# Two-layer hybrid encoder with top-k sparse attention, retention, gating and feed-forward

A Trainium2 kernel in Tile, and a series of changes to it. Each change is traced through the code, then its result is given.

The kernel runs `d["layers"]` encoder layers over nine tiles of 128 rows, where tile `DEC` = 4 holds the decode rows and the other eight the prompt. Activations are kept transposed in `xg1` and `xg2` as a float32r high part and a low part, weight slabs are split the same way by `load_slab`, and `mm3` makes its products from three matmuls into a PSUM tile from `bank`, whose tiles all share the tag `ps1`. Each layer scores keys, finds top-k thresholds with the generators of `searches`, which `advance` steps through during the retention passes, then runs the sparse attention (`look`, `gather`), the output projection with its layer norm and the feed-forward with its own. `run` holds back the second half of each work unit by `lag` units, one by default, and `fill` slips output-projection bursts into the attention of the last four prompt tiles. Tile derives the semaphore waits from the order in which the code reads and writes each tile.

## The inputs

The reference program's inputs, by name, type and shape:

~~~text
x_prompt: float32 [1, 1024, 1024]
x_sample: float32 [8, 16, 1024]
cache_b_k: float32 [2, 8, 256, 64]
cache_b_v: float32 [2, 8, 256, 64]
cache_b_kidx: float32 [2, 8, 256, 32]
state_ret: float32 [2, 8, 6, 64, 64]
state_ffn_conv: float32 [2, 8, 2, 2816]
w_in: float32 [2, 1024, 2856]
a_ln_g: float32 [2, 256]
a_ln_b: float32 [2, 256]
a_ws: float32 [2, 4, 128, 128]
a_bs: float32 [2, 4, 128]
c_gn_g: float32 [2, 384]
w_out: float32 [2, 1024, 1024]
ln1_g: float32 [2, 1024]
ln1_b: float32 [2, 1024]
w_gate: float32 [2, 1024, 2816]
w_up: float32 [2, 1024, 2816]
conv_w: float32 [2, 3, 2816]
conv_b: float32 [2, 2816]
w_down: float32 [2, 2816, 1024]
ln2_g: float32 [2, 1024]
ln2_b: float32 [2, 1024]
~~~

## The kernel

This version passes the check below. Parts that the changes do not touch are left out, as marked.

~~~python
import math
from contextlib import ExitStack
import numpy as np
import concourse.bass as bass
import concourse.tile as tile
from concourse import mybir
from concourse._compat import with_exitstack
F32 = mybir.dt.float32
F32R = mybir.dt.float32r
BF = mybir.dt.bfloat16
F16 = mybir.dt.float16
I32 = mybir.dt.int32
AF = mybir.ActivationFunctionType
ALU = mybir.AluOpType
AX = mybir.AxisListType
PSUM = bass.MemoryType.PSUM
P = 128
D = 1024
KC = 8
NP = 8
NT = 9
DEC = 4
G1 = [0, 1, 2, 3, 4]
G2 = [5, 6, 7, 8]
NF = 22
DEPTH = 2
SLABP = 150
LOWP = 1500
SETS = ((2, 3, 8), (4, 7), (5, 6))
ALPHA = (2 * DEPTH) ** 0.25
EPS = 1e-5
BIG = float(2.0 ** 100)
LOW = -3.0e38
TOPK = 256
TOPK_S = 68
SELT = list(range(2, NP))
FG = [(0, 2), (2, 4), (6, 4), (10, 4), (14, 4), (18, 4)]
def pt(i):
    return i if i < 4 else i + 1
@with_exitstack
def hybrid_encoder(ctx: ExitStack, tc: tile.TileContext, d: dict):
    nc = tc.nc
    ctx.enter_context(nc.allow_low_precision(reason="float32r parts of exact splits"))
    def pool(name, bufs=1, space=None, st=None, right=False):
        kw = dict(name=name, bufs=bufs)
        if space is not None:
            kw["space"] = space
        kw["reuse_waits"] = "tile"
        if right:
            kw["side"] = "right"
        return (st or ctx).enter_context(tc.tile_pool(**kw))
# ... lines 52 to 56 left out
    dramp = ctx.enter_context(tc.tile_pool(name="dramp", bufs=1, space=bass.MemoryType.DRAM))
    ident = cp.tile([P, P], F32, name="ident")
    mhalf = cp.tile([P, 40], F32, name="mhalf")
    nc.vector.memset(mhalf, -0.5)
    tm = cp.tile([P, P], F32, name="tm")
    bm = cp.tile([P, P], F32, name="bm")
    identb = cp.tile([P, P], BF, name="identb")
    xd = dramp.tile([NT, P, D], F32, name="xd")
    def bank(name):
        return ps1.tile([P, 512], F32, tag="ps1", name=name)
    def bcast_rows(ap1d, n):
        return bass.AP(tensor=ap1d.tensor, offset=ap1d.offset, ap=[[0, P], [1, n]])
    def load_slab(src, eng):
        n = src.shape[-1]
        h = slabp.tile([P, 2368], F32R, tag="sh", name="slab_h")[:, :n]
        l = slabp.tile([P, 2368], F32R, tag="sl", name="slab_l")[:, :n]
        for c in range(2):
            s = slice(c * n // 2, (c + 1) * n // 2)
            raw = rawp.tile([P, 1184], F32, tag="raw", name="raw")[:, :n // 2]
            nc.sync.dma_start(raw, src[:, s])
            if eng is nc.vector:
                nc.scalar.copy(h[:, s], raw)
                eng.tensor_tensor(l[:, s], raw, h[:, s].bitcast(F32), ALU.subtract)
            else:
                with tc.high_priority(offset=-SLABP):
                    for e in range(2):
                        r = slice(e * n // 4, (e + 1) * n // 4)
                        t = slice(s.start + r.start, s.start + r.stop)
                        nc.scalar.copy(h[:, t], raw[:, r])
                        eng.tensor_tensor(l[:, t], raw[:, r], h[:, t].bitcast(F32), ALU.subtract)
        return h, l
    plan = []
    for L in range(d["layers"]):
        plan.append((d["w_v"][L], nc.vector if L == 0 else nc.gpsimd))
        plan += [(d["w_s"][L, s], nc.gpsimd) for s in (1, 8, 2, 3, 4, 5, 6, 7, 9, 10)]
        plan += [(d["w_o"][L, s], nc.vector) for s in (0, 1, 2, 3)] * 2
        for _ in range(2):
            nxt = 0
            for g, (f0, nf) in enumerate(FG):
# ... lines 96 to 100 left out
    def next_slab(src):
        i = next_slab.i
        assert plan[i][0].offset == src.offset and plan[i][0].tensor.name == src.tensor.name
        while len(loaded) < min(len(plan), i + 2):
            loaded.append(load_slab(*plan[len(loaded)]))
        next_slab.i += 1
        out, loaded[i] = loaded[i], None
        return out
    next_slab.i = 0
    late = []
    def run(units, lag=1):
        for a, b in units:
            a()
            late.append(b)
            while len(late) > lag:
                late.pop(0)()
    def flush():
        while late:
            late.pop(0)()
    def mm3(out, lh, ll, rh, rl, first, last):
        nc.tensor.matmul(out, lh, rh, start=first, stop=False)
        nc.tensor.matmul(out, lh, rl, start=False, stop=False)
        nc.tensor.matmul(out, ll, rh, start=False, stop=last)
    def proj(out, xt, h, l, n):
        hv = h.rearrange("p (k n) -> p k n", k=KC)
        lv = l.rearrange("p (k n) -> p k n", k=KC)
        for k in range(KC):
            mm3(out, xt[:, 0, k, :], xt[:, 1, k, :], hv[:, k, :], lv[:, k, :], k == 0, k == KC - 1)
    xg1 = xgp.tile([P, 2, KC, 640], F32R, name="xg1")
    xg2 = xgp.tile([P, 2, KC, 512], F32R, name="xg2")
    xts = [xg1[:, :, :, P * j:P * j + P] for j in G1] + [xg2[:, :, :, P * (j - 5):P * (j - 5) + P] for j in G2]
    def put_hl(xt, k0, n, src):
        nc.scalar.copy(xt[:, 0, k0:k0 + n, :], src)
        nc.vector.tensor_tensor(xt[:, 1, k0:k0 + n, :], src,
                                xt[:, 0, k0:k0 + n, :].bitcast(F32), ALU.subtract)
    def transpose_into(xt, src):
        for c in range(2):
            b = bank("trx")
            bv = b.rearrange("p (k t) -> p k t", k=4)
            for k in range(4):
                nc.tensor.transpose(bv[:, k, :], src[:, (4 * c + k) * P:(4 * c + k + 1) * P], ident)
            put_hl(xt, 4 * c, 4, bv)
    def rstd_of(dst, var):
        n = dst.shape[-1]
        nc.vector.tensor_scalar(dst, var, EPS, None, op0=ALU.add)
        nc.gpsimd.tensor_tensor(dst, dst, mhalf[:dst.shape[0], :n], ALU.pow)
    def layer_norm_row(r, g, b, sp, eng):
        st = sp.tile([P, 2, 6], F32, tag="bnst", name="bnst", bufs=2)
        mv = sp.tile([P, 2], F32, tag="bnmv", name="bnmv", bufs=2)
        sc = sp.tile([P, 2], F32, tag="bnsc", name="bnsc", bufs=2)
        for c in range(2):
            nc.vector.bn_stats(st[:, c, :], r[:, c * 512:(c + 1) * 512])
        nc.vector.bn_aggr(mv, st)
        rstd_of(sc[:, 0:1], mv[:, 1:2])
        nc.vector.scalar_tensor_tensor(sc[:, 1:2], mv[:, 0:1], -1.0, sc[:, 0:1], op0=ALU.mult, op1=ALU.mult)
        nc.scalar.activation(r, r, AF.Identity, bias=sc[:, 1:2], scale=sc[:, 0:1])
        eng.tensor_tensor(r, r, g, ALU.mult)
        eng.tensor_tensor(r, r, b, ALU.add)
    pending = {}
    st0 = ExitStack()
    ip0 = pool("ip0", 4, st=st0, right=True)
    xins = {}
    def first_load(j, eng):
        xins[j] = ip0.tile([P, D], F32, name="xin")
        eng.dma_start(xins[j], d["x"][j])
    def first_input(j):
        transpose_into(xts[j], xins.pop(j))
        if j + 4 < NT:
            first_load(j + 4, nc.sync)
    for j in range(NT):
        pending[j] = (lambda j=j: first_input(j))
    def ready(j):
        f = pending.pop(j, None)
        if f is not None:
            f()
# ... lines 176 to 185 left out
    for L in range(d["layers"]):
        last_layer = L == d["layers"] - 1
        mixd = dramp.tile([NT, P, 640], F32, name=f"mixd{L}")
# ... lines 189 to 192 left out
        for i in SELT:
            sc[i] = scp.tile([P, P * (i + 1)], F32, name=f"sc{i}")
        sc[8] = scp.tile([P, 384], F32, name="sc8")
        wsc = scp.tile([P, NT, 8], F32, name="wsc")
        cand, cnt, thr, xin_, rej = [], [], [], [], []
        for q, tl in enumerate(SETS):
            n = len(tl)
            cand.append(scp.tile([P, n], I32, name=f"cand{q}"))
            cnt.append(scp.tile([P, n], F32, name=f"cnt{q}"))
            thr.append(scp.tile([P, n], F32, name=f"thr{q}"))
            xin_.append(scp.tile([P, n], I32, name=f"xin{q}"))
            rej.append(scp.tile([P, n], F32, name=f"rej{q}"))
        spare = scp.tile([P, 1024], F32, name="spare")
        junkv = spare[:, 0:512].bitcast(BF)
        junka = spare[:, 512:1024].bitcast(BF)
        thx = [scp.tile([P, len(tl)], F32, name=f"thx{q}") for q, tl in enumerate(SETS)]
        lmg = scp.tile([P, NT], F32, name="lmg")
        need = scp.tile([P, NT], F32, name="need")
        both = scp.tile([P, 512], F32, name="both")
# ... lines 212 to 215 left out
        vbuf = vp.tile([P, NT, 256], F32, name="vbuf")
# ... lines 217 to 223 left out
        kis = ip.tile([P, NP, P], F32R, name="kis", bufs=1)
        kflat = kis.rearrange("p i t -> p (i t)")
        kin = ip.tile([P, P], F32R, name="kin", bufs=1)
        tsel = ip.tile([P, P], F32, name="tsel", bufs=1)
        nc.sync.dma_start(tsel, d["c_tsel"])
        mask8 = ip.tile([P, 8], F32, name="mask8", bufs=1)
        nc.sync.dma_start(mask8, d["c_mask8"])
        selw = ip.tile([P, 240], F32, name="selw", bufs=1)
        nc.sync.dma_start(selw, d["c_selw"])
        own = ip.tile([P, P], F32, name="own", bufs=1)
# ... lines 234 to 238 left out
        def a_v(j):
# ... lines 240 to 246 left out
            kif = ip.tile([P, 32], F32, name="kif")
# ... lines 248 to 250 left out
            ks = ip.tile([P, 4, 32], F32R, name="ks", bufs=3)
# ... lines 252 to 255 left out
        def a_turn(j):
            ks = hold.pop(("ks", j))
            kt = bank("kt")
            nc.tensor.transpose(kt[:, :P], ks.rearrange("p a e -> p (a e)").bitcast(F32), ident)
            dst = kin if j == DEC else kis[:, j if j < 4 else j - 1, :]
            nc.scalar.copy(dst, kt[:, :P])
        def a_norm(j0, n):
            ng = 4 * n
            vv = vbuf[:, j0:j0 + n, :].rearrange("p j (g e) -> p (j g) e", e=64)
            s1 = ap_.tile([P, 12], F32, name="s1")[:, :ng]
# ... lines 266 to 270 left out
            s2 = ap_.tile([P, 12], F32, name="s2")[:, :ng]
# ... lines 272 to 278 left out
        def idx_proj(j):
            qs = None
            if j >= 2:
                pq = bank("pq")
                proj(pq[:, :256], xts[j], *sq_, 256)
                qs = ip.tile([P, 8, 2, 2, 32], F32R, name="qs", bufs=1)
                pqv = pq[:, :256].rearrange("p (h e) -> p h e", h=8)[:, :, None, :].to_broadcast([P, 8, 2, 32])
                nc.scalar.copy(qs[:, :, :, 0, :], pqv)
                nc.vector.tensor_tensor(qs[:, :, :, 1, :], pqv, qs[:, :, :, 0, :].bitcast(F32), ALU.subtract)
            hold[j] = qs
        def idx_turn(j):
# ... lines 290 to 292 left out
            if j == DEC:
                qT = ip.tile([P, 8, P], F32R, name="qTd", bufs=1)
            else:
                qT = ip.tile([P, 8, P], F32R, name="qT", bufs=2)
# ... lines 297 to 307 left out
        def halves(w):
            return (1, w) if w <= 512 else (2, w // 2)
        def score(i, h0, h1):
# ... lines 311 to 313 left out
            for h in range(h0, h1):
                for a in range(nh):
# ... lines 316 to 318 left out
                    rl = ip.tile([P, 512], F32, name="rl", bufs=3)
# ... lines 320 to 328 left out
        def decode_weights():
            wm = ip.tile([P, 8, 8], F32, name="wm", bufs=1)
            nc.vector.tensor_tensor(wm, mask8[:, :, None].to_broadcast([P, 8, 8]),
                                    wsc[:, None, DEC, :].to_broadcast([P, 8, 8]), ALU.mult)
            pw = bank("pw")
            nc.tensor.matmul(pw[:, :64], tsel, wm.rearrange("p b h -> p (b h)"), start=True, stop=True)
            wm2 = ip.tile([P, 8, 8], F32, name="wm2", bufs=1)
            nc.vector.tensor_tensor(wm2, pw[:, :64].rearrange("p (b h) -> p b h", b=8),
                                    mask8[:, None, :].to_broadcast([P, 8, 8]), ALU.mult)
            wht = ip.tile([P, 8], F32, name="wht", bufs=1)
            nc.vector.tensor_reduce(wht, wm2, AX.X, ALU.add)
            dq["w"] = wht
        def decode_score(b):
            rk = ip.tile([P, 256], F32, name="rk")
            for q in range(4):
                nc.sync.dma_start(rk[32 * q:32 * q + 32], d["ckiT"][L, :, b * 256:(b + 1) * 256])
            kch = ip.tile([P, 256], F32R, name="kch", bufs=1)
            kic = ip.tile([P, 256], F32R, name="kic")
# ... lines 347 to 353 left out
            rl = ip.tile([P, 384], F32, name="rld", bufs=1)
            nc.vector.tensor_scalar(rl[:, :384], lg[:, :384], 0.0, wht[:, b:b + 1], op0=ALU.max, op1=ALU.mult)
            dq["rl", b] = rl
        def decode_sum(b):
            if b == 0:
                dq["acc"] = bank("accs")
            acc = dq["acc"]
            nc.tensor.matmul(acc[:, :384], selw[:, 112 - 16 * b:240 - 16 * b], dq.pop(("rl", b))[:, :384], start=b == 0, stop=b == 7)
            if b == 7:
                nc.scalar.copy(sc[8][:, :256], acc[:, :256])
                nc.vector.tensor_tensor(sc[8][:, 256:384], acc[:, 256:384], own, ALU.mult)
                nc.vector.tensor_scalar(own, own, -LOW, LOW, op0=ALU.mult, op1=ALU.add)
                nc.vector.tensor_tensor(sc[8][:, 256:384], sc[8][:, 256:384], own, ALU.add)
        def a_u(j):
            pu = bank("pu")
            proj(pu[:, :256], xts[j], *su, 256)
            u = up.tile([P, 256], F32, name="u")
            nc.scalar.activation(u, pu[:, :256], AF.Gelu_apprx_tanh)
            hold["u", j] = u
        def a_gate(j):
# ... lines 374 to 379 left out
            ma = up.tile([P, 256], F32, name="ma")
# ... lines 381 to 385 left out
        def nop():
            pass
# ... lines 388 to 390 left out
            def dec_unit(b=b):
                if b > 0:
                    decode_sum(b - 1)
                if b < 8:
                    decode_score(b)
            fills.insert(3 + 2 * b, dec_unit)
        fills.reverse()
        def with_fill(f, n):
            def g():
                f()
                for _ in range(n):
                    if fills:
                        fills.pop()()
            return g
# ... lines 405 to 416 left out
        wst = up.tile([P, 2, 4, P], F32, name="wst", bufs=1)
        nc.sync.dma_start(wst, d["a_wsT"][L])
        ab = up.tile([P, 2, 4], F32, name="ab", bufs=1)
# ... lines 420 to 431 left out
        def kof(i):
            return TOPK_S if i == 8 else TOPK
        def count_lt(q, c, i):
            w = sc[i].shape[1]
            nc.vector.tensor_scalar(junkv[:, :w], sc[i], cand[q][:, c:c + 1].bitcast(F32), None,
                                    op0=ALU.is_lt, op1=ALU.add, accum_out=cnt[q][:, c:c + 1])
        def sum_sign(dst, q, c, i):
            w = sc[i].shape[1]
            nc.scalar.activation(junka[:, :w], sc[i], AF.Sign, bias=cand[q][:, c:c + 1].bitcast(F32), scale=-1.0,
                                 accum_out=dst)
        def search(q):
# ... lines 443 to 449 left out
            for b in range(31, -1, -1):
# ... lines 451 to 459 left out
                else:
                    nc.vector.tensor_scalar(xin_[q], rej[q], float(1 << b), float(1 << (b - 1)) if b else 0.0,
                                            op0=ALU.mult, op1=ALU.add)
                    nc.vector.tensor_tensor(cand[q], cand[q], xin_[q], ALU.bitwise_xor)
                yield
            if signs:
                nc.vector.tensor_copy(xin_[q], cand[q])
                nc.vector.tensor_scalar(cand[q], cand[q], 0x7FFFFFFF, None, op0=ALU.bitwise_and)
                nc.vector.scalar_tensor_tensor(cand[q].bitcast(F32), cand[q].bitcast(F32), 1.25 * 2.0 ** -24, xin_[q].bitcast(F32),
                                               op0=ALU.mult, op1=ALU.add)
                for c, i in enumerate(tl):
                    count_lt(q, c, i)
# ... lines 472 to 475 left out
        def select(q, c, dst, pre, eq):
            i = SETS[q][c]
            w = sc[i].shape[1]
            T = cand[q][:, c:c + 1].bitcast(F32)
            sum_sign(lmg[:, i:i + 1], q, c, i)
            nc.vector.tensor_scalar(eq, sc[i], T, None, op0=ALU.is_equal)
            nc.vector.tensor_tensor_scan(pre, eq, eq, 0.0, op0=ALU.add, op1=ALU.max)
            nc.vector.tensor_tensor(need[:, i:i + 1], lmg[:, i:i + 1], pre[:, w - 1:w], ALU.add)
            nc.vector.tensor_scalar(need[:, i:i + 1], need[:, i:i + 1], 0.5, kof(i) - 0.5 * w, op0=ALU.mult, op1=ALU.add)
            nc.vector.scalar_tensor_tensor(eq, pre, need[:, i:i + 1], eq, op0=ALU.is_le, op1=ALU.mult)
            nc.vector.scalar_tensor_tensor(eq, sc[i], T, eq, op0=ALU.is_gt, op1=ALU.add)
            nc.vector.tensor_scalar(dst, eq, -1.0, BIG, op0=ALU.add, op1=ALU.mult)
            bias[i] = dst
        def searches():
            gens = [search(q) for q in range(len(SETS))]
            while gens:
                for g in list(gens):
                    if next(g, 0) is not None:
                        gens.remove(g)
                    yield
            for c, i in enumerate(SETS[0]):
                w = sc[i].shape[1]
                select(0, c, sc[i].bitcast(BF)[:, :w], prel[:, :w], eql[:, :w])
                yield
        todo_search = searches()
        n_search = 2 * 33 + 33 + 2 + 3
        def advance():
            advance.due += n_search / 60.0
            while advance.due >= 1.0:
                advance.due -= 1.0
                with tc.high_priority(offset=-LOWP):
                    next(todo_search, 0)
        advance.due = 0.0
        lay_c = ExitStack()
        c1 = pool(f"c1_{L}", 1, st=lay_c)
        cw = pool(f"cw{L}", 2, st=lay_c)
        cosb = c1.tile([P, NT, 32], F32, name="cosb")
        nc.sync.dma_start(cosb, d["c_cos"])
        sinb = c1.tile([P, NT, 2, 32], F32, name="sinb")
        nc.sync.dma_start(sinb, d["c_sin"])
        decp = c1.tile([P, 2, 3, 4], F32, name="decp")
        nc.sync.dma_start(decp, d["c_dec"])
        gch = c1.tile([P, 2, 3], F32, name="gch")
        nc.sync.dma_start(gch, d["c_gch"])
        mask4 = c1.tile([P, 4, P], F32, name="mask4")
        nc.sync.dma_start(mask4, d["c_mask4"])
        m8 = c1.tile([P, 8], F32, name="m8")
        nc.sync.dma_start(m8, d["c_mask8"])
        gng = c1.tile([P, 384], F32, name="gng")
        nc.sync.dma_start(gng, bcast_rows(d["c_gn_g"][L], 384))
        nc.gpsimd.tensor_scalar(gng, gng, 0.5, None, op0=ALU.mult)
        qbd = c1.tile([P, NT, 2, P], F32, name="qbd")
        nc.gpsimd.memset(qbd[0:64, :, 1, :], 0.0)
        nc.gpsimd.memset(qbd[64:128, :, 0, :], 0.0)
        kdT = c1.tile([P, NT, P], F32, name="kdT")
        kd = c1.tile([P, NT, P], F32, name="kd")
        yb = c1.tile([P, NT, P], F32, name="yb")
        sg = c1.tile([P, NT, P], F32, name="sg")
        sqc = c1.tile([P, 5, P], F32, name="sqc")
        qdd = c1.tile([P, 2, P], F32, name="qdd")
        def c_qk(p, j, slab):
# ... lines 537 to 539 left out
            t1 = cw.tile([P, 4, 2, 32], F32, name="t1")
# ... lines 541 to 543 left out
            t2 = cw.tile([P, 4, 2, 32], F32, name="t2")
            for a in range(2):
                nc.vector.tensor_tensor(t2[:, :, a, :], pv4[:, :, 1 - a, :],
                                        sinb[:, j, a:a + 1, :].to_broadcast([P, 4, 32]), ALU.mult)
            nc.vector.tensor_tensor(t1, t1, t2, ALU.add)
            dj = 1 if j == DEC else 0
            t1v = t1.rearrange("p b a e -> p b (a e)")
            qd = cw.tile([P, 2, 64], F32, name="qd", bufs=4)
            eng = nc.vector if j < 4 else nc.gpsimd
            eng.tensor_tensor(qd, t1v[:, 0:2, :],
                                    decp[:, dj, p, 0:2, None].to_broadcast([P, 2, 64]), ALU.mult)
            kdj = kd[:, j, :].rearrange("p (h e) -> p h e", h=2)
            eng.tensor_tensor(kdj, t1v[:, 2:4, :],
                                    decp[:, dj, p, 2:4, None].to_broadcast([P, 2, 64]), ALU.mult)
            hold["qd"] = qd
        def c_turn(p, j, qd_of):
            qd = qd_of[j]
            tb = bank("trc")
            nc.tensor.transpose(tb[:, 0:P], qd.rearrange("p h e -> p (h e)"), ident)
            nc.tensor.transpose(tb[:, P:2 * P], kd[:, j, :], ident)
            nc.scalar.copy(qbd[0:64, j, 0, :], tb[0:64, 0:P])
            nc.scalar.copy(qbd[64:128, j, 1, :], tb[64:128, 0:P])
            nc.scalar.copy(kdT[:, j, :], tb[:, P:2 * P])
            if j == DEC:
                for h in range(2):
                    dup = cw.tile([P, 2, 64], F32, name="dup")
                    nc.gpsimd.tensor_copy(dup, qd[:, h:h + 1, :].to_broadcast([P, 2, 64]))
                    tb2 = bank("trd")
                    nc.tensor.transpose(tb2[:, :P], dup.rearrange("p a e -> p (a e)"), ident)
                    nc.scalar.copy(qdd[:, h, :], tb2[:, :P])
                    qm = cw.tile([P, 4, P], F32, name="qm")
                    nc.gpsimd.tensor_tensor(qm, qdd[:, h:h + 1, :].to_broadcast([P, 4, P]), mask4, ALU.mult)
                    hold["qm", h] = qm
        def c_vg(p, j, slab, st):
            pss = bank("pss")
            nc.tensor.matmul(pss[:, :256], kdT[:, j, :], qbd[:, j].rearrange("p h t -> p (h t)"), start=True, stop=True)
            pv = bank("pvg")
            proj(pv[:, :256], xts[j], *slab, 256)
            pm = cw.tile([P, 2, P], F32, name="pm")
# ... lines 583 to 585 left out
            v = cw.tile([P, P], F32, name="vc")
            nc.scalar.copy(v, pv[:, 0:P])
            th = cw.tile([P, P], F32, name="th")
            nc.scalar.activation(th, pv[:, P:2 * P], AF.Tanh, scale=0.5)
            nc.vector.scalar_tensor_tensor(sg[:, j, :], th, 1.0, pv[:, P:2 * P], op0=ALU.add, op1=ALU.mult)
            st[j] = (pm, v)
            if j == DEC:
                for h in range(2):
                    vx = cw.tile([P, 8, 64], F32, name="vx")
# ... lines 595 to 597 left out
        def c_out(p, j, st):
            pm, v = st.pop(j)
            py = bank("py")
            R = st.get("R")
            if j != DEC:
                pkv = bank("pkv")
                for h in range(2):
                    hs = slice(64 * h, 64 * h + 64)
                    nc.tensor.matmul(pkv[hs, 0:64], kd[:, j, hs], v[:, hs], start=True, stop=True)
                    nc.tensor.matmul(py[:, hs], pm[:, h, :], v[:, hs], start=True, stop=R is None)
                    if R is not None:
                        nc.tensor.matmul(py[:, hs], qbd[:, j, h, :], R, start=False, stop=True)
                nc.scalar.copy(yb[:, j, :], py[:, :P])
                Rn = cw.tile([P, 64], F32, name="Rn")
                if R is not None:
                    nc.vector.tensor_tensor(Rn, pkv[:, 0:64], R, ALU.add)
                nc.vector.tensor_scalar(Rn, Rn if R is not None else pkv[:, 0:64], gch[:, 0, p:p + 1], None, op0=ALU.mult)
                st["R"] = Rn
                if j == NT - 1:
                    nc.sync.dma_start(d["o_ret_p"][L, p], Rn)
            else:
                pso = bank("pso")
                for h in range(2):
                    hs = slice(64 * h, 64 * h + 64)
                    nc.tensor.matmul(py[:, hs], pm[:, h, :], v[:, hs], start=True, stop=False)
                    r0, qm, vx = hold.pop(("r0", h)), hold.pop(("qm", h)), hold.pop(("vx", h))
                    for b in range(4):
                        nc.tensor.matmul(py[:, hs], qm[:, b, :], r0[:, b, :], start=False, stop=b == 3)
                    nc.tensor.matmul(pso[hs, :], kd[:, j, hs], vx.rearrange("p b e -> p (b e)"), start=True, stop=True)
                nc.scalar.copy(yb[:, j, :], py[:, :P])
                ru = hold.pop("ru")
                nc.vector.tensor_tensor(ru, pso, ru, ALU.add)
                nc.vector.tensor_scalar(ru, ru, gch[:, 1, p:p + 1], None, op0=ALU.mult)
                nc.sync.dma_start(d["o_ret_s"][L, p], ru)
        def c_norm(p, j0, n):
            yj = yb[:, j0:j0 + n, :]
            sj = sg[:, j0:j0 + n, :]
            yv = yj.rearrange("p j (h e) -> p (j h) e", h=2)
            s1 = cw.tile([P, 10], F32, name="cs1")[:, :2 * n]
            s2 = cw.tile([P, 10], F32, name="cs2")[:, :2 * n]
            sqv = sqc[:, :n, :].rearrange("p j (h e) -> p (j h) e", h=2)
            def mean():
                nc.vector.tensor_reduce(s1, yv, AX.X, ALU.add)
                nc.vector.tensor_scalar(s1, s1, 1.0 / 64, None, op0=ALU.mult)
                nc.gpsimd.tensor_tensor(yv, yv, s1[:, :, None].to_broadcast([P, 2 * n, 64]), ALU.subtract)
            def var():
                nc.scalar.activation(sqv, yv, AF.Square)
                nc.vector.tensor_reduce(s2, sqv, AX.X, ALU.add)
                nc.vector.tensor_scalar(s2, s2, 1.0 / 64, None, op0=ALU.mult)
                rstd_of(s2, s2)
            def scale():
                nc.gpsimd.tensor_tensor(sj, sj, gng[:, None, p * P:(p + 1) * P].to_broadcast([P, n, P]), ALU.mult)
                nc.gpsimd.tensor_tensor(yv, yv, s2[:, :, None].to_broadcast([P, 2 * n, 64]), ALU.mult)
            def gate():
                nc.gpsimd.tensor_tensor(yj, yj, sj, ALU.mult)
                nc.sync.dma_start(mixd[j0:j0 + n, :, 256 + p * P:256 + (p + 1) * P].rearrange("j p e -> p j e"), yj)
            stages.extend([mean, var, scale, gate])
        stages = []
        def tick():
            advance()
            if stages:
                stages.pop(0)()
        for p in range(3):
            slab = next_slab(d["w_s"][L, 2 + 2 * p])
            for h in range(2):
                r0 = cw.tile([P, 4, 64], F32, name="r0")
                nc.sync.dma_start(r0, d["r0s"][L, 2 * p + h])
                hold["r0", h] = r0
            ru = cw.tile([P, 512], F32, name="ru", bufs=1)
            nc.sync.dma_start(ru, d["r0u"][L, p])
            hold["ru"] = ru
            qds = {}
            def qk1(j, p=p, slab=slab, qds=qds):
                c_qk(p, j, slab)
                qds[j] = hold.pop("qd")
# ... lines 673 to 675 left out
            def out1(j, p=p, st=st):
                c_out(p, j, st)
                if j == DEC:
                    c_norm(p, 0, 5)
                if j == NT - 1:
                    c_norm(p, 5, 4)
# ... lines 682 to 690 left out
        kA = bp.tile([P, NP, P], F32R, name="kA")
        kB = bp.tile([P, NP, P], F32R, name="kB")
        kAf = kA.rearrange("p i t -> p (i t)")
        kBf = kB.rearrange("p i t -> p (i t)")
        vh = bp.tile([P, NT, 64], F32R, name="vh")
        vl = bp.tile([P, NT, 64], F32R, name="vl")
        biash = {i: bp.tile([P, sc[i].shape[1]], BF, name=f"bias{i}") for i in (4, 5, 6, 7)}
# ... lines 698 to 704 left out
        smk = b1.tile([P, 256], BF, name="smk", bufs=1)
        nc.gpsimd.memset(smk, 0.0)
        nc.gpsimd.memset(smk[0:64, 192:256], -BIG)
        rowsel = b1.tile([P, 8, 6, 16], BF, name="rowsel", bufs=1)
        nc.gpsimd.tensor_copy(rowsel, identb.rearrange("p (b t) -> p b t", b=8)[:, :, None, :].to_broadcast([P, 8, 6, 16]))
        kAn = b1.tile([P, P], F32R, name="kAn", bufs=1)
        kBn = b1.tile([P, P], F32R, name="kBn", bufs=1)
        qSd = b1.tile([P, 8, 6, 16], F32R, name="qSd", bufs=1)
        s1 = next_slab(d["w_s"][L, 9])
        s2 = next_slab(d["w_s"][L, 10])
        def b_proj(j, part):
# ... lines 716 to 721 left out
            kv = b1.tile([P, P], F32, name="kv", bufs=1)
# ... lines 723 to 725 left out
            ks = b1.tile([P, 2, 2, 64], F32R, name="kss", bufs=1)
# ... lines 727 to 731 left out
            qs = b1.tile([P, 6, 2, 64], F32R, name="qss", bufs=1)
# ... lines 733 to 755 left out
        def look(i, par, wp):
# ... lines 757 to 761 left out
            for hh in range(3):
                h = 2 * hh + par
                pr = wp.tile([P, 512 if i < 4 else 1024], F32, name="pr", bufs=5)
                st = wp.tile([P, 2], F32, name="ast", bufs=6)
                for a in range(nh):
                    s = slice(a * wh, (a + 1) * wh)
                    lg = bank("lg")
                    nc.tensor.matmul(lg[:, :wh], xt[:, h // 3, 5 + h % 3, :], kAf[:, s], start=True, stop=False)
                    nc.tensor.matmul(lg[:, :wh], xt[:, h // 3, 5 + h % 3, :], kBf[:, s], start=False, stop=True)
                    nc.vector.tensor_tensor_reduce(pr[:, s], lg[:, :wh], bi[:, s], -0.125,
                                                   st[:, 0:1] if a else 3.0e38, ALU.add, ALU.min, st[:, 0:1])
                nc.scalar.activation(pr[:, :w], pr[:, :w], AF.Exp, bias=st[:, 0:1], scale=-1.0, accum_out=st[:, 1:2])
                nc.vector.reciprocal(st[:, 1:2], st[:, 1:2])
# ... lines 775 to 777 left out
        def gather(i, par, wp, nb, fill):
            mt = xts[pt(i)]
            ph = hold.pop(("p", i, par))
            po = bank("po")
            hs = slice(64 * par, 64 * par + 64)
            late = []
            for c in range(i + 1):
# ... lines 785 to 788 left out
                pth = wp.tile([P, 384], F32R, name="pth", bufs=nb)
                ptl = wp.tile([P, 384], F32R, name="ptl", bufs=nb)
# ... lines 791 to 795 left out
                late.append(lambda vj=vj, c=c, pth=pth, ptl=ptl:
                            mm3(po[0:64, :384], vh[:, vj], vl[:, vj], pth, ptl, c == 0, c == i))
                if c == min(1, i) or i > 5 and c == 4:
                    fill()
            for f in late:
                f()
            ov = po[0:64, :384].rearrange("p (h t) -> p h t", h=3)
            nc.scalar.copy(mt[hs, 0, 2:5, :], ov)
            nc.vector.tensor_tensor(mt[hs, 1, 2:5, :], ov, mt[hs, 0, 2:5, :].bitcast(F32), ALU.subtract)
        def prep_dec(b):
            rk = b1.tile([P, 256], F32, name="rkd")
            for q in range(2):
                nc.sync.dma_start(rk[64 * q:64 * q + 64], d["ckT"][L, :, b, :])
            kh = b1.tile([P, 256], F32R, name="khd")
            kl = b1.tile([P, 256], F32R, name="kld")
            nc.scalar.copy(kh, rk)
            nc.gpsimd.tensor_tensor(kl, rk, kh.bitcast(F32), ALU.subtract)
            hold["kd", b] = (kh, kl)
            if b % 2 == 0:
                cv = b1.tile([P, 2, 2, 64], F32, name="cvd", bufs=1)
                nc.sync.dma_start(cv, d["cv"][L, b:b + 2].rearrange("b p c e -> p b c e"))
                cvh = b1.tile([P, 2, 2, 64], F32R, name="cvh")
                cvl = b1.tile([P, 2, 2, 64], F32R, name="cvl")
                nc.scalar.copy(cvh, cv)
                nc.gpsimd.tensor_tensor(cvl, cv, cvh.bitcast(F32), ALU.subtract)
                for bb in range(2):
                    hold["cv", b + bb] = (cvh[:, bb], cvl[:, bb])
        def look_dec(bq):
            prs = []
            for b in (2 * bq, 2 * bq + 1):
# ... lines 826 to 828 left out
                nc.tensor.matmul(lg[:96, 0:384], rowsel[:, b].rearrange("p h t -> p (h t)"), bias[8],
                                 start=True, stop=False)
                nc.tensor.matmul(lg[:96, 256:384], lhs, kAn, start=False, stop=False)
                nc.tensor.matmul(lg[:96, 256:384], lhs, kBn, start=False, stop=False)
                nc.tensor.matmul(lg[:96, 0:256], lhs, kh, start=False, stop=False)
                nc.tensor.matmul(lg[:96, 0:256], lhs, kl, start=False, stop=True)
                if b < 6:
                    prep_dec(b + 2)
                st = b1.tile([P, 2], F32, name="dst", bufs=4)
                nc.vector.tensor_reduce(st[:96, 0:1], lg[:96, :384], AX.X, ALU.max, negate=True)
                nc.vector.tensor_scalar(st[:96, 0:1], st[:96, 0:1], 0.125, None, op0=ALU.mult)
                pr = b1.tile([P, 512], F32, name="pr", bufs=5)
# ... lines 841 to 845 left out
        def gather_dec(bq, fill):
# ... lines 847 to 849 left out
            for pr in hold.pop(("pd", bq)):
# ... lines 851 to 853 left out
                pth = b1.tile([P, 384], F32R, name="pth", bufs=3)
                ptl = b1.tile([P, 384], F32R, name="ptl", bufs=3)
# ... lines 856 to 873 left out
        def mix_rest(j, wp):
            ml = wp.tile([P, 640], F32, name="ml", bufs=1)
# ... lines 876 to 893 left out
        def work(n=1):
            for _ in range(n):
                if steps:
                    steps.pop()()
# ... lines 898 to 916 left out
        lay_s.close()
        x1s = [None] * NT
        fst = ExitStack()
        xp1 = pool(f"xp1_{L}", 1, st=fst)
        for j in G1:
            x1s[j] = xp1.tile([P, D], F32, name=f"x1_{j}")
            nc.sync.dma_start(x1s[j], x_src[j])
        turn1 = []
        def w_out(j, s, slab):
            cs = slice(256 * s, 256 * s + 256)
            po = bank("pwo")
            proj(po[:, :256], xts[j], *slab, 256)
            nc.vector.scalar_tensor_tensor(x1s[j][:, cs], x1s[j][:, cs], ALPHA, po[:, :256],
                                           op0=ALU.mult, op1=ALU.add)
        bursts = [(s, j) for s in range(4) for j in G1][::-1]
        def fill():
            if bursts:
                s, j = bursts.pop()
                if j == 0:
                    fill.slab = next_slab(d["w_o"][L, s])
                w_out(j, s, fill.slab)
        lay_b2 = ExitStack()
        b2 = pool(f"b2_{L}", 2, st=lay_b2, right=True)
        for i in range(4, 8):
            for par in range(2):
                def first(i=i, par=par):
                    look(i, par, b2)
                    fill()
                def second(i=i, par=par):
                    gather(i, par, b2, 4, fill)
                    if par:
                        mix_rest(pt(i), b2)
                run([(first, second)])
        flush()
# ... lines 951 to 954 left out
        st0 = ExitStack()
        xp2 = pool(f"xp2_{L}", 1, st=st0, right=True)
        so = ExitStack()
        lnp = pool(f"lnp{L}", 1, st=so, right=True)
        g1 = lnp.tile([P, D], F32, name="g1")
        nc.sync.dma_start(g1, bcast_rows(d["ln1_g"][L], D))
        b1t = lnp.tile([P, D], F32, name="b1t")
        nc.sync.dma_start(b1t, bcast_rows(d["ln1_b"][L], D))
        for j in G2:
            x1s[j] = xp2.tile([P, D], F32, name=f"x1_{j}")
            nc.sync.dma_start(x1s[j], x_src[j])
        def norm1(j):
            layer_norm_row(x1s[j], g1, b1t, lnp, nc.gpsimd if j in G1 else nc.vector)
            turn1.append(j)
        tonorm = list(G1)
        for s in range(4):
            slab = next_slab(d["w_o"][L, s])
            for j in G2:
                w_out(j, s, slab)
                if tonorm:
                    norm1(tonorm.pop(0))
                if s == 3:
                    norm1(j)
                if s >= 1 and turn1 and turn1[0] in G1:
                    t = turn1.pop(0)
                    transpose_into(xts[t], x1s[t])
        fp = pool(f"fp{L}", 1, st=fst)
        fw = pool(f"fw{L}", 2, st=fst)
        cwt = fp.tile([P, NF, 4], F32, name="cwt")
        nc.sync.dma_start(cwt, d["conv"][L])
        stc = fp.tile([P, NF, 16], F32, name="stc")
        nc.sync.dma_start(stc, d["st_conv"][L])
        tails = fp.tile([P, NF, 16], F32, name="tails")
        tailp = fp.tile([P, NF, 2], F32, name="tailp")
        tail1 = fp.tile([P, NF, 2], F32, name="tail1")
        for gi, grp in enumerate((G1, G2)):
# ... lines 991 to 994 left out
            def gate_up(f):
# ... lines 996 to 999 left out
                for a in range(2):
# ... lines 1001 to 1007 left out
                    if a == 0:
                        hx = fw.tile([P, 658], F32, name="hx")
                        ct = fw.tile([P, 640], F32, name="ct")
# ... lines 1011 to 1037 left out
                ah = fw.tile([P, 640], F32R, name="ah", bufs=5)
                al = fw.tile([P, 640], F32R, name="al", bufs=5)
# ... lines 1040 to 1042 left out
                if gi == 0:
                    if turn1:
                        t = turn1.pop(0)
                        transpose_into(xts[t], x1s[t])
                elif f < len(G1):
                    ready(G1[f])
            def down(g):
                f0, nf = FG[g]
# ... lines 1051 to 1063 left out
                for nh, q, j in order:
                    if not final and q == 0:
                        cur = views[nh]()
                    hv, lv = got[nh] if final else cur
                    po = bank("pdn")
                    for fi in range(nf):
                        ah, al = aT[f0 + fi]
                        ts_ = slice(P * q, P * q + P)
                        mm3(po, ah[:, ts_], al[:, ts_], hv[:, fi, :], lv[:, fi, :], fi == 0, fi == nf - 1)
                    cs = slice(512 * nh, 512 * nh + 512)
                    nc.vector.scalar_tensor_tensor(x1s[j][:, cs], x1s[j][:, cs], ALPHA if g == 0 else 1.0, po,
                                                   op0=ALU.mult, op1=ALU.add)
                    if final and nh == 1:
                        norm2(j)
            def norm2(j):
                layer_norm_row(x1s[j], g2, b2, fw, nc.gpsimd if j in G1 else nc.vector)
                if last_layer:
                    nc.sync.dma_start(d["o_y"][j], x1s[j])
                else:
                    nc.sync.dma_start(xd[j], x1s[j])
                    pending[j] = lambda j=j, t=x1s[j]: transpose_into(xts[j], t)
            def last_rows():
                tb = bank("trt")
                nc.tensor.transpose(tb[:44, :P], tailp.rearrange("p f w -> p (f w)"), ident)
                trow = fw.tile([P, P], F32, name="trow")
                nc.scalar.copy(trow[:44], tb[:44, :P])
                nc.sync.dma_start(d["o_conv_p"][L], trow[:44])
                for c in range(3):
# ... lines 1092 to 1094 left out
                    trow = fw.tile([P, P], F32, name="trow")
# ... lines 1096 to 1098 left out
            for g, (f0, nf) in enumerate(FG):
# ... lines 1100 to 1102 left out
                if g == 0 and gi == 0:
                    while turn1:
                        t = turn1.pop(0)
                        transpose_into(xts[t], x1s[t])
                    so.close()
                    so = ExitStack()
                    fl = pool(f"fl{L}", 1, st=so, right=True)
                    g2 = fl.tile([P, D], F32, name="g2")
                    nc.sync.dma_start(g2, bcast_rows(d["ln2_g"][L], D))
                    b2 = fl.tile([P, D], F32, name="b2")
                    nc.sync.dma_start(b2, bcast_rows(d["ln2_b"][L], D))
                if gi == 1 and g == len(FG) - 1:
                    last_rows()
# ... lines 1116 to 1167 left out
_A, _UV = 0, 256
_ORDER = [0, 1, 2, 3, 8, 4, 5, 6, 7]
def _pack(inp, layers=DEPTH):
# ... lines 1171 to 1175 left out
    def cols(*rs):
        ix = np.concatenate([np.arange(lo, hi) for lo, hi in rs])
        return w[..., ix].transpose(0, 2, 1, 3).reshape(DEPTH, P, -1)
# ... lines 1179 to 1196 left out
    wsd = np.tile(f["a_ws"][:, :, :16, :16], (1, 1, 8, 8)).transpose(0, 3, 1, 2)
    a["a_wsT"] = np.stack([ws, wsd], 2)
    bt = f["a_bs"].transpose(0, 2, 1)
    bd = np.tile(f["a_bs"][:, :, :16], (1, 1, 8)).transpose(0, 2, 1)
# ... lines 1201 to 1215 left out
_OUTS = {
# ... lines 1217 to 1236 left out
def _build(arrays, layers=DEPTH):
    import concourse.bacc as bacc
    nc = bacc.Bacc("TRN2", target_bir_lowering=False, num_devices=1)
    d = {"layers": layers}
    for k, v in arrays.items():
        d[k] = nc.dram_tensor(k, v.shape, mybir.dt.from_np(v.dtype), kind="ExternalInput").ap()
    for k, s in _OUTS.items():
        d[k] = nc.dram_tensor(k, s, F32, kind="ExternalOutput").ap()
    with tile.TileContext(nc, schedule_with_timeline_sim=True) as tc:
        hybrid_encoder(tc, d)
    return nc
def kernel(**inputs):
    from concourse.bass_utils import run_bass_kernel_spmd
    arrays = _pack(inputs)
    nc = _build(arrays)
    r = run_bass_kernel_spmd(nc, [arrays], core_ids=[0])
    return _unpack({k: r.results[0][k] for k in _OUTS})
~~~

## The check

Each version is built for the chip and then run in the instruction-level simulator with its race detector on. The run must end, and the outputs must be finite and agree with the reference within bounds. A version can fail by a data race (a PSUM bank conflict among them), a semaphore race, a deadlock, NaN or inf, wrong values, a read of memory that it has not written, or a refusal by the build. The simulator fills memory that was never written with NaN and refuses most reads of bytes that still belong to an earlier tile. Tile gives a tile its slot at its first write; tiles of one tag take their slots in the order in which the code first writes them, while other ready work may be reordered; a deadlock over slots is found when the kernel is built.

## Change 1, to the kernel above

~~~diff
--- before.py
+++ after.py
@@ -86,6 +86,9 @@
                         eng.tensor_tensor(l[:, t], raw[:, r], h[:, t].bitcast(F32), ALU.subtract)
         return h, l
     plan = []
+    PP, VV, VP = (nc.gpsimd, nc.gpsimd), (nc.vector, nc.vector), (nc.vector, nc.gpsimd)
+    NORM1 = 5 * [VP] + 4 * [VV]
+    NORM2 = 5 * [PP] + 4 * [VV]
     for L in range(d["layers"]):
         plan.append((d["w_v"][L], nc.vector if L == 0 else nc.gpsimd))
         plan += [(d["w_s"][L, s], nc.gpsimd) for s in (1, 8, 2, 3, 4, 5, 6, 7, 9, 10)]
@@ -144,7 +147,7 @@
         n = dst.shape[-1]
         nc.vector.tensor_scalar(dst, var, EPS, None, op0=ALU.add)
         nc.gpsimd.tensor_tensor(dst, dst, mhalf[:dst.shape[0], :n], ALU.pow)
-    def layer_norm_row(r, g, b, sp, eng):
+    def norm_rows(r, sp):
         st = sp.tile([P, 2, 6], F32, tag="bnst", name="bnst", bufs=2)
         mv = sp.tile([P, 2], F32, tag="bnmv", name="bnmv", bufs=2)
         sc = sp.tile([P, 2], F32, tag="bnsc", name="bnsc", bufs=2)
@@ -154,8 +157,9 @@
         rstd_of(sc[:, 0:1], mv[:, 1:2])
         nc.vector.scalar_tensor_tensor(sc[:, 1:2], mv[:, 0:1], -1.0, sc[:, 0:1], op0=ALU.mult, op1=ALU.mult)
         nc.scalar.activation(r, r, AF.Identity, bias=sc[:, 1:2], scale=sc[:, 0:1])
-        eng.tensor_tensor(r, r, g, ALU.mult)
-        eng.tensor_tensor(r, r, b, ALU.add)
+    def affine_rows(r, g, b, engs):
+        engs[0].tensor_tensor(r, r, g, ALU.mult)
+        engs[1].tensor_tensor(r, r, b, ALU.add)
     pending = {}
     st0 = ExitStack()
     ip0 = pool("ip0", 4, st=st0, right=True)
@@ -964,7 +968,9 @@
             x1s[j] = xp2.tile([P, D], F32, name=f"x1_{j}")
             nc.sync.dma_start(x1s[j], x_src[j])
         def norm1(j):
-            layer_norm_row(x1s[j], g1, b1t, lnp, nc.gpsimd if j in G1 else nc.vector)
+            if j in G2:
+                norm_rows(x1s[j], lnp)
+            affine_rows(x1s[j], g1, b1t, NORM1[j])
             turn1.append(j)
         tonorm = list(G1)
         for s in range(4):
@@ -1076,7 +1082,8 @@
                     if final and nh == 1:
                         norm2(j)
             def norm2(j):
-                layer_norm_row(x1s[j], g2, b2, fw, nc.gpsimd if j in G1 else nc.vector)
+                norm_rows(x1s[j], fw)
+                affine_rows(x1s[j], g2, b2, NORM2[j])
                 if last_layer:
                     nc.sync.dma_start(d["o_y"][j], x1s[j])
                 else:
~~~

The change splits `layer_norm_row` into `norm_rows` and `affine_rows`, calls `norm_rows` from `norm1` only for rows in `G2`, and picks the engines of the gain and bias steps from `NORM1` and `NORM2`. Two things are to be checked: whether every `x1s[j]` of `G1` is normalised before `norm1` applies `affine_rows`, and whether the bias add on `nc.gpsimd` is ordered after the gain multiply on `nc.vector`.

`norm_rows` is a name this diff brings in, and it replaces `layer_norm_row`, so its callers are the two that the diff shows. `norm2` calls it for every row. `norm1` calls it under `if j in G2:`, for j = 5 to 8. For j = 0 to 4, `x1s[j]` holds the `x_src` load after four `w_out` updates, each `ALPHA` times the old slice plus `po`. `tonorm = list(G1)` sends these five rows into `norm1`, where mean, variance and `rstd_of` are skipped. Gain and bias land on raw residual sums.

For those rows `NORM1[j]` is `VP`: the multiply runs on `nc.vector`, the add on `nc.gpsimd`. Both work in place on `r`, so Tile sees a read after a write and makes the add wait. This place holds.

`transpose_into(xts[t], x1s[t])` then feeds the unnormalised rows to the feed-forward, and `down` adds its product onto `ALPHA` times the same rows. `norm2` normalises that different sum, `d["o_y"][j]` receives it in the last layer, and `pending[j]` hands it to the next layer before that.

Verdict: it gives wrong values.

Result: the version gave wrong values.

~~~text
output 0 (1, 1024, 1024): relative error 7.208e-01 (under 2e-2 is asked for); farthest at (0, 504, 161): 8.498702049255371 for -9.87412166595459
output 1 (8, 16, 1024): relative error 9.966e-01 (under 2e-2 is asked for); farthest at (0, 4, 344): -7.3471999168396 for 9.63636302947998
output 2 (2, 1, 1024, 64): relative error 2.931e-01 (under 2e-2 is asked for); farthest at (1, 0, 247, 47): -2.0083093643188477 for 4.846288681030273
output 3 (2, 1, 1024, 64): relative error 2.899e-01 (under 2e-2 is asked for); farthest at (1, 0, 493, 63): -2.972320318222046 for 3.4040088653564453
output 4 (2, 1, 1024, 32): relative error 2.875e-01 (under 2e-2 is asked for); farthest at (1, 0, 443, 11): 9.345434188842773 for 2.337120771408081
[cut]
~~~

## Change 2, to the kernel above

~~~diff
--- before.py
+++ after.py
@@ -500,11 +500,10 @@
         todo_search = searches()
         n_search = 2 * 33 + 33 + 2 + 3
         def advance():
-            advance.due += n_search / 60.0
+            advance.due += n_search / 30.0
             while advance.due >= 1.0:
                 advance.due -= 1.0
-                with tc.high_priority(offset=-LOWP):
-                    next(todo_search, 0)
+                next(todo_search, 0)
         advance.due = 0.0
         lay_c = ExitStack()
         c1 = pool(f"c1_{L}", 1, st=lay_c)
@@ -799,7 +798,7 @@
                     fill()
             for f in late:
                 f()
-            ov = po[0:64, :384].rearrange("p (h t) -> p h t", h=3)
+            ov = po[hs, :384].rearrange("p (h t) -> p h t", h=3)
             nc.scalar.copy(mt[hs, 0, 2:5, :], ov)
             nc.vector.tensor_tensor(mt[hs, 1, 2:5, :], ov, mt[hs, 0, 2:5, :].bitcast(F32), ALU.subtract)
         def prep_dec(b):
@@ -1242,7 +1241,7 @@
         d[k] = nc.dram_tensor(k, v.shape, mybir.dt.from_np(v.dtype), kind="ExternalInput").ap()
     for k, s in _OUTS.items():
         d[k] = nc.dram_tensor(k, s, F32, kind="ExternalOutput").ap()
-    with tile.TileContext(nc, schedule_with_timeline_sim=True) as tc:
+    with tile.TileContext(nc) as tc:
         hybrid_encoder(tc, d)
     return nc
 def kernel(**inputs):
~~~

The change doubles the pace of `advance`, drops its lowered priority, has `gather` read `po` at `hs`, and builds `TileContext` without `schedule_with_timeline_sim`. Two things are to be checked: whether every `sc` tile is complete in program order before `todo_search` reads it at the new pace, and whether the partitions of `po` that `ov` reads are those the `mm3` calls in `gather` write for both values of `par`.

`n_search` is 2 * 33 + 33 + 2 + 3 = 104. A call of `advance` used to add 1.73 to `advance.due` and now adds 3.47, so the first call traces three steps in place of one. The generators still yield their steps in the same order, and the printed steps work on tiles such as `sc`, `cand` and `cnt` and on the junk views. None of them names `po`, so the pace does not bear on what `gather` reads.

In `gather`, `po = bank("po")` is a tile of 128 partitions with the tag `ps1`. Every accumulating call is `mm3(po[0:64, :384], ...)`, whose output is partitions 0 to 63 for either value of `par`. `hs` is `slice(64 * par, 64 * par + 64)`. With `par` = 0 it names the written half.

With `par` = 1 it names partitions 64 to 127, which these calls never write. The slots of `ps1` were used before by taller PSUM tiles; the matmuls into `lg[:96, 0:384]` in `look_dec` reach partition 95. `nc.scalar.copy(mt[hs, 0, 2:5, :], ov)` therefore reads bytes that still belong to earlier tiles, and the simulator refuses it. A chip would copy stale numbers into `mt`.

Verdict: it reads memory that it has not written, or goes out of bounds.

Result: the version read memory that it had not written, or went out of bounds.

~~~text
RuntimeError: Attempt to read data for psum tensor po_5551 (id: 357) accessed memory that's potentially conflicting with
  - tp_5413 (line 66, id: 349)
  - lgdec_5505 (line 66, id: 355)
~~~

## Change 3, to the kernel above

This one passes the check and is taken as given; later changes start from it.

~~~diff
--- before.py
+++ after.py
@@ -500,11 +500,10 @@
         todo_search = searches()
         n_search = 2 * 33 + 33 + 2 + 3
         def advance():
-            advance.due += n_search / 60.0
+            advance.due += n_search / 30.0
             while advance.due >= 1.0:
                 advance.due -= 1.0
-                with tc.high_priority(offset=-LOWP):
-                    next(todo_search, 0)
+                next(todo_search, 0)
         advance.due = 0.0
         lay_c = ExitStack()
         c1 = pool(f"c1_{L}", 1, st=lay_c)
@@ -1242,7 +1241,7 @@
         d[k] = nc.dram_tensor(k, v.shape, mybir.dt.from_np(v.dtype), kind="ExternalInput").ap()
     for k, s in _OUTS.items():
         d[k] = nc.dram_tensor(k, s, F32, kind="ExternalOutput").ap()
-    with tile.TileContext(nc, schedule_with_timeline_sim=True) as tc:
+    with tile.TileContext(nc) as tc:
         hybrid_encoder(tc, d)
     return nc
 def kernel(**inputs):
~~~

## Change 4, on top of change 3

~~~diff
--- before.py
+++ after.py
@@ -548,11 +548,10 @@
             dj = 1 if j == DEC else 0
             t1v = t1.rearrange("p b a e -> p b (a e)")
             qd = cw.tile([P, 2, 64], F32, name="qd", bufs=4)
-            eng = nc.vector if j < 4 else nc.gpsimd
-            eng.tensor_tensor(qd, t1v[:, 0:2, :],
+            nc.gpsimd.tensor_tensor(qd, t1v[:, 0:2, :],
                                     decp[:, dj, p, 0:2, None].to_broadcast([P, 2, 64]), ALU.mult)
             kdj = kd[:, j, :].rearrange("p (h e) -> p h e", h=2)
-            eng.tensor_tensor(kdj, t1v[:, 2:4, :],
+            nc.gpsimd.tensor_tensor(kdj, t1v[:, 2:4, :],
                                     decp[:, dj, p, 2:4, None].to_broadcast([P, 2, 64]), ALU.mult)
             hold["qd"] = qd
         def c_turn(p, j, qd_of):
@@ -626,7 +625,7 @@
                 nc.scalar.copy(yb[:, j, :], py[:, :P])
                 ru = hold.pop("ru")
                 nc.vector.tensor_tensor(ru, pso, ru, ALU.add)
-                nc.vector.tensor_scalar(ru, ru, gch[:, 1, p:p + 1], None, op0=ALU.mult)
+                nc.gpsimd.tensor_scalar(ru, ru, gch[:, 1, p:p + 1], None, op0=ALU.mult)
                 nc.sync.dma_start(d["o_ret_s"][L, p], ru)
         def c_norm(p, j0, n):
             yj = yb[:, j0:j0 + n, :]
~~~

The change issues the decay multiplies that write `qd` and `kdj` on `nc.gpsimd` for every `j`, and moves the scaling of `ru` by `gch` from `nc.vector` to `nc.gpsimd`. Two things are to be checked: whether every operand of the moved instructions lies in SBUF, and whether the readers of `qd`, `kd` and `ru`, the `o_ret_s` DMA included, wait for the `nc.gpsimd` writes.

For `j` from 4 to 8 `eng` was already `nc.gpsimd`, so the decay multiplies move only for `j` = 0 to 3. Their operands are `qd` and `t1v` from `cw`, and `decp` and `kd` from `c1`. The scaling of `ru` uses `ru` from `cw` and `gch` from `c1`. `pool` passes a `space` only when one is given, and `c1` and `cw` are opened without it, so all of them lie in SBUF. The Trainium skill's page on PSUM bars GpSimd from that memory; the PSUM operand `pso` is read only by `nc.vector.tensor_tensor(ru, pso, ru, ALU.add)`, which stays.

`qd` and `kd[:, j, :]` are read by the transposes in `c_turn`, and `kd` again by the matmuls in `c_out`. Each names the tile written, so Tile makes the tensor engine wait for the GpSimd write. `ru` runs through load, add, multiply in place, then the DMA to `o_ret_s`, and each link is a read after a write on one tile. Its single slot goes to the next `p` only after that DMA. `qd` keeps `bufs=4` and the same uses, so slot lifetimes are unchanged.

Verdict: it passes the check.

Result: the version passed the check.
